# A change to a kernel

A Trainium2 kernel in Tile. Each change is traced through the code before it is run; then its result is given, and at the end why.

## The inputs

From the reference program:

~~~python
D_MODEL = 1024
BATCH = 1
SEQ = 512
DEPTH = 2
DEC_BATCH = 8
DEC_SEQ = 8
PAST_LEN = 4096
PAGE_SIZE = 128
N_EVEN = (DEPTH + 1) // 2
N_ODD = DEPTH // 2
MIX_HALF = D_MODEL // 2
A_WIDTH = MIX_HALF
CONV_W = 3
B_KDIM = 128
B_VDIM = 128
B_HEADS = MIX_HALF // B_VDIM
C_KDIM = 128
C_VDIM = 128
C_HEADS = MIX_HALF // C_VDIM
D_HDIM = 64
D_HEADS = MIX_HALF // D_HDIM
D_WIDTH = D_HEADS * D_HDIM
D_W_RANK = 64
D_A_RANK = 64
D_G_RANK = 128
D_FF = ((8 * D_MODEL // 3 + 127) // 128) * 128
N_MEM = 256
X_HEADS = 4
X_HDIM = D_MODEL // X_HEADS
CHUNK = 64
NORM_EPS = 1e-6
RWKV_GN_EPS = 64e-5
ROPE_BASE = 10000.0
EVEN_SIZES = (A_WIDTH, A_WIDTH, A_WIDTH, B_HEADS * B_KDIM, B_HEADS * B_KDIM, B_HEADS * B_VDIM, B_HEADS * B_VDIM)
C_SIZES = (C_HEADS * C_KDIM, C_HEADS * C_KDIM, C_HEADS * C_VDIM, C_HEADS * C_VDIM)
D_SIZES = (D_WIDTH, D_WIDTH, D_WIDTH, D_W_RANK, D_A_RANK, D_G_RANK)
EVEN_IN = sum(EVEN_SIZES)
C_IN = sum(C_SIZES)
D_IN = sum(D_SIZES)
ODD_IN = C_IN + D_IN
~~~

The reference program's inputs, by name, type and shape:

~~~text
x_prompt: float32 [1, 512, 1024]
x_sample: float32 [8, 8, 1024]
state_conv: float32 [1, 8, 2, 512]
state_hgrn: float32 [1, 8, 4, 128, 128]
state_ret: float32 [1, 8, 4, 128, 128]
state_rwkv: float32 [1, 8, 8, 64, 64]
state_shift: float32 [1, 8, 1792]
cache_mem_k: float32 [2, 8, 256, 4, 256]
cache_mem_v: float32 [2, 8, 256, 4, 256]
mem_prompt: float32 [1, 256, 1024]
ffn1_norm: float32 [2, 1024]
ffn1_w_gu: float32 [2, 1024, 5632]
ffn1_w_down: float32 [2, 2816, 1024]
mix_norm: float32 [2, 1024]
even_w_in: float32 [1, 1024, 3584]
even_w_out: float32 [1, 1024, 1024]
conv_w: float32 [1, 3, 512]
hgrn_lb: float32 [2, 512]
hgrn_gnorm: float32 [1, 512]
odd_w_in: float32 [1, 1024, 3840]
odd_w_out: float32 [1, 1024, 1024]
ret_gnorm: float32 [1, 512]
rwkv_mu: float32 [1, 1792]
rwkv_w0: float32 [1, 512]
rwkv_w2: float32 [1, 64, 512]
rwkv_a0: float32 [1, 512]
rwkv_a2: float32 [1, 64, 512]
rwkv_g2: float32 [1, 128, 512]
rwkv_k_k: float32 [1, 512]
rwkv_k_a: float32 [1, 512]
rwkv_r_k: float32 [1, 8, 64]
rwkv_lnx_g: float32 [1, 512]
rwkv_lnx_b: float32 [1, 512]
xattn_norm: float32 [2, 1024]
mem_norm: float32 [2, 1024]
xattn_wq: float32 [2, 1024, 1024]
xattn_wkv: float32 [2, 1024, 2048]
xattn_wo: float32 [2, 1024, 1024]
ffn2_norm: float32 [2, 1024]
ffn2_w_gu: float32 [2, 1024, 5632]
ffn2_w_down: float32 [2, 2816, 1024]
final_norm: float32 [1024]
~~~

## The kernel

This version passes the check below. Parts that the changes do not touch are left out, as marked.

~~~python
import math
from contextlib import ExitStack
import ml_dtypes
import numpy as np
import concourse.bass as bass
import concourse.tile as tile
from concourse import mybir
F32 = mybir.dt.float32
F32R = mybir.dt.float32r
U8 = mybir.dt.uint8
BF16 = mybir.dt.bfloat16
AF = mybir.ActivationFunctionType
ALU = mybir.AluOpType
AX = mybir.AxisListType
P = 128
D = 1024
KD = D // P
TP = 512
NB = 8
TS = 8
T = TP + NB * TS
TH = T // 2
FF = 2816
KF = FF // P
MEM = 256
EPS = 1e-6
GN_EPS = 64e-5
# ... lines 28 to 51 left out
def shape_constants():
# ... lines 53 to 62 left out
    for nm, C, n in (('', 128, 128), ('_s', 8, 64)):
# ... lines 64 to 81 left out
        same = (k[:, None] // C) == (k[None, :] // C)
# ... lines 83 to 96 left out
    half = 64
# ... lines 98 to 106 left out
        same = (i[:, None] // (2 * s)) == (i[None, :] // (2 * s))
        lv[:, n + 1] = same & ((i[:, None] // s) % 2 == 0) & ((i[None, :] // s) % 2 == 1)
    return out, msk, rope, lv.reshape(P, -1)
def pack(parts, dtype):
    off, w = {}, 0
    for k, v in parts.items():
        off[k] = (w, v.shape[1])
        w += v.shape[1]
    return off, np.ascontiguousarray(np.concatenate([v.astype(dtype) for v in parts.values()], 1))
def constants():
# ... lines 117 to 119 left out
    _, rblob = pack(rope, np.float32)
    return o1, o2, {'c_blob': blob, 'c_mask': mblob, 'c_rope': rblob, 'c_level': level}
COFF, MOFF, CARR = constants()
class Net:
# ... lines 124 to 127 left out
        self.wp = sb("weights", 2)
        self.kp = sb("chunks", 1)
        self.sp = sb("small", 4)
# ... lines 131 to 133 left out
        self.bufs = dict(m=7, g0=6, g1=6, t0=3, t1=3)
        self.n = 0
        self.tmp = 't'
        self.lane = 0
    def nm(self, s):
        self.n += 1
        return f"{s}{self.n}"
    def ct(self, tag, dt=F32):
        if tag in ('g', 't'):
            tag += str(self.lane)
        return self.kp.tile([P, T], dt, tag=tag, bufs=self.bufs[tag], name=self.nm(tag))
    def ct2(self, lane, dt=F32):
# ... lines 146 to 155 left out
    def small(self, w, dt=F32, tag=None, bufs=4):
        if tag == 'S0':
            return self.sp.tile([P, w], dt, tag=tag, bufs=bufs, name=self.nm("S0"))
        return self.sp.tile([P, w], dt, tag=f"{tag or 's'}_{w}_{self.lane}", bufs=bufs, name=self.nm("s"))
    def psd(self):
        return self.pd.tile([P, 2, 512], F32, tag="d", name=self.nm("pd"))
    def psm(self, lane=None):
        lane = self.lane if lane is None else lane
        return self.pm.tile([P, 512], F32, tag=f"m{lane}", bufs=2, name=self.nm("pm"))
    @staticmethod
    def v2(ap):
        return ap.rearrange("p (a n) -> p a n", a=2)
# ... lines 168 to 188 left out
    def setup_rest(self):
# ... lines 190 to 195 left out
        def rest():
# ... lines 197 to 205 left out
    def run(steps):
        for _ in steps:
            pass
    def raw(self):
        return self.wp.tile([P, 2048], F32, tag="raw", bufs=2, name=self.nm("raw"))
# ... lines 211 to 213 left out
        for i, src in enumerate(rows):
# ... lines 215 to 227 left out
    def load_vecs(self, tag, names, queue):
        nc, a = self.nc, self.a
        raw = self.ct('m')[:, :P]
# ... lines 231 to 249 left out
    def unit(self, *srcs, ksplit=False):
        nc = self.nc
        nk = srcs[0].shape[0] // P
        cols = sum(s.shape[1] for s in srcs)
        raw = self.raw()[:, :nk * cols].rearrange("p (k f) -> p k f", k=nk)
        c = 0
        for s in srcs:
            nc.sync.dma_start(raw[:, :, c:c + s.shape[1]], s.rearrange("(k p) f -> p k f", p=P))
            c += s.shape[1]
        out = []
        if ksplit:
            for k in range(0, nk, nk // 2):
                h = self.wp.tile([P, nk // 2, cols], F32R, tag="wh", bufs=3, name=self.nm("wh"))
                l = self.wp.tile([P, nk // 2, cols], F32R, tag="wl", bufs=3, name=self.nm("wl"))
                nc.scalar.copy(h, raw[:, k:k + nk // 2])
                nc.vector.tensor_sub(l, raw[:, k:k + nk // 2], h.bitcast(F32))
                out.append((h, l))
            return out
        step = 1024 // nk // P * P
        for c in range(0, cols, step):
            n = nk * step
            h = self.wp.tile([P, 1024], F32R, tag="wh", bufs=3, name=self.nm("wh"))
            l = self.wp.tile([P, 1024], F32R, tag="wl", bufs=3, name=self.nm("wl"))
            h, l = (t[:, :n].rearrange("p (k f) -> p k f", k=nk) for t in (h, l))
            nc.scalar.copy(h, raw[:, :, c:c + step])
            nc.vector.tensor_sub(l, raw[:, :, c:c + step], h.bitcast(F32))
            out += [(h[:, :, m:m + P], l[:, :, m:m + P]) for m in range(0, step, P)]
        return out
    def mm3(self, w, xin):
        nc = self.nc
        wh, wl = w
        ps = self.psd()
        nk = len(xin)
        for k, (xh, xl) in enumerate(xin):
            for w, xs in ((wh, (xh, xl)), (wl, (xh,))):
                for xi, x in enumerate(xs):
                    for hf in range(2):
                        nc.tensor.matmul(
                            ps[:, hf, :TH], w[:, k], x[:, hf * TH:(hf + 1) * TH],
                            start=(k == 0 and w is wh and xi == 0), stop=(k == nk - 1 and w is wl))
        return ps[:, :, :TH]
    TOKENS_EARLY, TOKENS_LATE = ('B11', 'T1', 'B21', 'T4'), ('T2', 'B22', 'T3')
    def product(self, ps, w, x, more=False):
        (wh, wl), (xh, xl) = w, x
        n = wh.shape[1]
        for j in range(n):
            for i, (a, b) in enumerate(((wh, xh), (wh, xl), (wl, xh))):
                self.nc.tensor.matmul(ps, a[:, j], b[:, j], start=(not more and j + i == 0),
                                      stop=(j == n - 1 and i == 2), skip_group_check=more)
    def token_forms(self, c, name, base, late):
        nc = self.nc
        if c == 0:
            self.xf, self.late = {}, []
            for f in self.TOKENS_EARLY + self.TOKENS_LATE:
                h, l = (self.kp.tile([P, 2 * T], F32R, tag="y", bufs=6, name=self.nm("y")) if f in self.TOKENS_LATE else
                        self.kp.tile([P, 2 * T], F32R, tag=f"x{i}", bufs=4, name=self.nm("x")) for i in range(2))
# ... lines 306 to 309 left out
        (x11, x12), (x21, x22) = ((self.xT[:, k, :TH], self.xT[:, k, TH:]) for k in (c - 1, c))
        g1, g2 = self.vec(name, base + c - 1), self.vec(name, base + c)
        ta, tb = self.v2(self.ct('g1')), self.v2(self.ct('t0'))
        t1, t2, t4, t3 = ta[:, 0], ta[:, 1], tb[:, 0], tb[:, 1]
        def put(f, src, g):
            h, l = (t[:, j] for t in self.xf[f])
            if g is None:
                nc.scalar.copy(h, src)
                nc.vector.tensor_sub(l, src, h.bitcast(F32))
            else:
                nc.scalar.activation(h, src, AF.Identity, scale=g)
                nc.vector.scalar_tensor_tensor(l, src, g, h.bitcast(F32), ALU.mult, ALU.subtract)
        nc.vector.tensor_sub(t1, x12, x11)
        put('B11', x11, g1)
        nc.scalar.activation(t1, t1, AF.Identity, scale=g1)
        put('T1', t1, None)
        put('B21', x21, g2)
        nc.vector.scalar_tensor_tensor(t2, x22, g2, t1, ALU.mult, ALU.subtract)
        nc.vector.scalar_tensor_tensor(t4, x21, g2, t2, ALU.mult, ALU.subtract)
        put('T4', t4, None)
        def rest():
            put('T2', t2, None)
            put('B22', x22, g2)
            nc.vector.scalar_tensor_tensor(t3, x11, g1, t2, ALU.mult, ALU.subtract)
            put('T3', t3, None)
        self.late.append(rest)
        if c == KD - 1 or not late:
            for r in self.late:
                r()
            self.late = []
    def split(self, x, tag='y'):
        if tag == 'y':
            t = self.pair(F32R)
            h, l = t[:, 0], t[:, 1]
        else:
            h, l = self.ct(tag, F32R), self.ct(tag, F32R)
        self.nc.scalar.copy(h, x)
        self.nc.vector.tensor_sub(l, x, h.bitcast(F32))
        return h, l
    def norm_chunk(self, c, name, base, squares=True, late=False):
# ... lines 350 to 352 left out
        if c == 0:
            self.xn = []
            self.acc = self.kp.tile([P, T], F32, tag="acc", bufs=1, name=self.nm("acc"))
        if name[:3] == 'ffn':
            self.token_forms(c, name, base, late)
        elif name != 'final_norm':
# ... lines 359 to 362 left out
            self.xn.append((h, l))
        else:
# ... lines 365 to 368 left out
            self.xn.append(h)
        if squares:
            self.square(c, nc.vector if name == 'final_norm' and c == KD - 1 else nc.gpsimd)
    def square(self, c, eng):
# ... lines 373 to 375 left out
        if c:
            eng.tensor_add(self.acc, self.acc, sq)
    TOK = (0, 128, 256, 384, 448)
    def token_sums(self, sq, rhs):
        g = rhs.shape[1]
        ps = self.psm()
        for i, t0 in enumerate(self.TOK):
            self.nc.tensor.matmul(ps[:, i * g:(i + 1) * g], sq[:, t0:t0 + P], rhs)
        return ps[:, :5 * g]
    def inv_rms(self, sq, rhs, scale, eps):
        ps = self.token_sums(sq, rhs)
        rs = self.small(ps.shape[1])
        self.rsqrt(rs, ps, scale, eps)
        return rs
    def rsqrt(self, rs, x, scale, eps):
        nc = self.nc
        w = x.shape[1]
        ms, st, t = (self.small(w, tag=n, bufs=2) for n in ("ms", "st", "nt"))
        if scale is None:
            nc.vector.tensor_scalar(ms, x, 1e-24, None, ALU.max)
            nc.scalar.activation(st, ms, AF.Sqrt)
        else:
            nc.scalar.activation(st, x, AF.Sqrt, scale=scale, bias=eps)
            nc.vector.tensor_scalar(ms, x, scale, eps, ALU.mult, ALU.add)
        nc.vector.reciprocal(rs, st)
        nc.vector.tensor_mul(t, rs, rs)
        nc.vector.tensor_mul(t, t, ms)
        nc.vector.tensor_scalar(t, t, -0.5, 1.5, ALU.mult, ALU.add)
        nc.vector.tensor_mul(rs, rs, t)
    def inv_rms_all(self, sq, lhsT, scale, eps, out, t, paired=False):
        nc = self.nc
        if paired:
            ps = self.psd()
            ps = [ps[:, 0], ps[:, 1]]
        else:
            ps = [self.psm(), self.psm()]
        half = [slice(0, TH), slice(TH, T)]
        for hf, hs in enumerate(half):
            nc.tensor.matmul(ps[hf][:, :TH], lhsT, sq[:, hs])
        for hf, hs in enumerate(half):
            nc.scalar.activation(t[:, hs], ps[hf][:, :TH], AF.Ln, scale=scale, bias=self.eps[:, int(eps != EPS):][:, :1])
        nc.scalar.activation(out, t, AF.Exp, scale=-0.5)
        nc.vector.scalar_tensor_tensor(t, out, -0.5 * scale, out, ALU.mult, ALU.mult)
        for hf, hs in enumerate(half):
            nc.vector.scalar_tensor_tensor(t[:, hs], ps[hf][:, :TH], eps / scale, t[:, hs], ALU.add, ALU.mult)
        nc.vector.scalar_tensor_tensor(out, t, 1.5, out, ALU.add, ALU.mult)
        return out
    def norm_finish(self, paired=False):
        self.rstd = self.kp.tile([P, T], F32, tag="rstd", bufs=1, name=self.nm("rstd"))
        self.inv_rms_all(self.acc, self.cst('one').to_broadcast([P, P]), 1.0 / D, EPS, self.rstd, self.tt(),
                         paired)
    def ffn(self, l, which, nxt, begin=None, then=None):
# ... lines 428 to 478 stand in the diff
        x.update(self.xf)
        st.emit()
    def col_scale(self, ps):
        t = self.tt()
        self.nc.vector.tensor_mul(self.v2(t), ps, self.v2(self.rstd))
        return t
    def half_tanh(self, ps):
        nc = self.nc
        z, t = self.tt(), self.tt()
        nc.vector.tensor_mul(self.v2(z), ps, self.v2(self.rstd_h))
        nc.scalar.activation(t, z, AF.Tanh)
        return z, t
    def silu_of(self, ps):
        z, t = self.half_tanh(ps)
        out = self.ct('m')
        self.nc.vector.scalar_tensor_tensor(out, t, 1.0, z, ALU.add, ALU.mult)
        return out
    def half_rstd(self):
        self.rstd_h = self.kp.tile([P, T], F32, tag="acc", bufs=1, name=self.nm("rh"))
        self.nc.scalar.mul(self.rstd_h, self.rstd, 0.5)
    def token_major(self, x, tag, scale=None, sample=True):
        nc = self.nc
        ps = self.psm()
        if not isinstance(x, list):
            x = [x[:, c * P:min(T, (c + 1) * P)] for c in range(5)]
        for c in range(4):
            if isinstance(x[c], tuple):
                for r, half in enumerate(x[c]):
                    nc.tensor.matmul(ps[r * 64:(r + 1) * 64, c * P:(c + 1) * P], half, self.ident)
            else:
                nc.tensor.transpose(ps[:, c * P:(c + 1) * P], x[c], self.ident)
        v = self.ct(tag)
        if scale is None:
            nc.scalar.copy(v[:, :TP], ps)
# ... lines 513 to 515 left out
    def token_major_s(self, x, scale=None):
        nc = self.nc
        ps = self.psm()
        nc.tensor.transpose(ps[:64, :P], x, self.ident)
        v = self.small(P, tag="tok", bufs=3)
        if scale is None:
            nc.scalar.copy(v[:64], ps[:64, :P])
# ... lines 523 to 525 left out
    def linear_heads(self, h, att, atts, qh, ktok, kstok, vtok, vstok, dec, dec_s, s_in, s_out, p_out):
        nc = self.nc
        o = self.ct('g')
        S = None
        for c in range(4):
# ... lines 531 to 535 left out
            nc.scalar.copy(o[:, cs], ps[:, :P])
            pu = self.psm()
            nc.tensor.matmul(pu[:, :P], ktok[:, cs], vtok[:, cs])
            Sn = self.small(P, tag="S", bufs=2)
            if c == 0:
                nc.vector.tensor_copy(Sn, pu[:, :P])
            else:
                nc.vector.scalar_tensor_tensor(Sn, S, dec(c), pu[:, :P], ALU.mult, ALU.add)
            S = Sn
        nc.sync.dma_start(p_out, S)
        s0 = []
        for hf in range(2):
            s0.append(self.small(512, tag="S0", bufs=2).rearrange("p (b v) -> p b v", b=4))
            nc.sync.dma_start(s0[hf], s_in[hf * 4:(hf + 1) * 4].rearrange("b k v -> k b v"))
        ps = self.psm()
        nc.tensor.matmul(ps[:, :64], vstok[:64], atts[:64])
        pi = self.psm()
        for b in range(NB):
            nc.tensor.matmul(pi[:, b * TS:(b + 1) * TS], s0[b // 4][:, b % 4], qh[:, TP + b * TS:TP + (b + 1) * TS])
        nc.scalar.copy(o[:, TP:], ps[:, :64])
        nc.vector.tensor_add(o[:, TP:], o[:, TP:], pi[:, :64])
        shp = [64, 4, P]
        for hf in range(2):
            bs = slice(hf * 4, (hf + 1) * 4)
            vm = self.ct('g')[:64, :512].rearrange("p (b v) -> p b v", b=4)
# ... lines 561 to 564 left out
            if isinstance(dec_s, float):
                nc.gpsimd.tensor_scalar(s0[hf], s0[hf], dec_s, None, ALU.mult)
            else:
                nc.gpsimd.tensor_mul(s0[hf], s0[hf], dec_s[:, bs].unsqueeze(2).to_broadcast([P, 4, P]))
            sv = s0[hf].rearrange("p b v -> p (b v)")
            nc.vector.tensor_add(sv, sv, pu)
            nc.sync.dma_start(s_out[bs].rearrange("b k v -> k b v"), s0[hf])
        return o
    def head_norm(self, o, gn, sg):
        nc = self.nc
        sq = self.ct('g')
        nc.scalar.activation(sq, o, AF.Square)
        rs = self.inv_rms_all(sq, self.cst('one').to_broadcast([P, P]), 1.0 / P, EPS, self.ct('g'), self.tt())
        nc.vector.scalar_tensor_tensor(o, o, gn, rs, ALU.mult, ALU.mult)
        nc.vector.tensor_mul(sg, o, sg)
        return sg
    def gla(self, h, q, f, k, vt):
        nc, a, o_ = self.nc, self.a, self.o
        vtok, vstok = vt
        R, att = self.ct('g'), self.ct('g')
        for li in range(8):
            s = LEVELS[li - 1] if li else 0
            n = T if s <= 4 else TP
            if li:
                w = lambda t: t[:, :n].rearrange("p (b two s) -> p b two s", two=2, s=s)
                Z = self.ct('g')
                zv, qv, kv, fv, rv = w(Z), w(q), w(k), w(f), w(R)
                nc.vector.tensor_mul(zv[:, :, 1], qv[:, :, 1], fv[:, :, 1])
                if s == 1:
                    nc.scalar.copy(zv[:, :, 0], kv[:, :, 0])
                else:
                    nc.vector.tensor_mul(zv[:, :, 0], kv[:, :, 0], rv[:, :, 0])
# ... lines 597 to 614 left out
            if li:
                shp = [P, n // (2 * s), s]
                if s == 1:
                    nc.scalar.activation(rv[:, :, 1], fv[:, :, 0], AF.Copy, scale=0.0, bias=1.0)
                    nc.scalar.copy(rv[:, :, 0], fv[:, :, 1])
# ... lines 620 to 629 left out
    def even_mixer(self, filler, nxt):
        nc, a, o = self.nc, self.a, self.o
        self.tmp = 't'
# ... lines 633 to 638 left out
        mx, e0, e1, c1, c0 = (lb[:, i] for i in range(5))
# ... lines 640 to 651 left out
        def proj(h):
            self.lane = h % 2
            uf, uq = self.unit(col(4, h), col(3, h))
            _, t = self.half_tanh(self.mm3(uf, xn))
# ... lines 656 to 671 left out
        self.lane = 1
# ... lines 673 to 675 left out
        st = self.vec('state_conv', 0, 64).rearrange("p (b t c) -> p b t c", b=NB, t=2)
# ... lines 677 to 702 left out
        ps = self.psm()
# ... lines 704 to 709 left out
        self.lane = 0
        self.out_proj(w_out[:512], [y_a[c] for c in range(4)], None)
        p = proj(3)
        self.lane = 0
# ... lines 714 to 716 left out
        self.lane = 0
# ... lines 718 to 722 left out
        for c0 in range(0, D, cols):
# ... lines 724 to 747 left out
        ps = self.psm()
# ... lines 749 to 761 left out
    def shift_mix(self, ps, ci, dst):
# ... lines 763 to 767 left out
        st = self.vec('state_shift', 0, 112).rearrange("p (b c) -> p b c", b=NB)
# ... lines 769 to 771 left out
            dst = self.kp.tile([P, T], F32, tag="rstd", bufs=1, name="sgd")
# ... lines 773 to 778 left out
        for hf in range(2):
# ... lines 780 to 796 left out
        for hs, ps in self.halves(self.cst('bo64'), sq):
# ... lines 798 to 812 left out
        for hs, ps in self.halves(wa[:64], self.la[:64]):
            nc.scalar.activation(lw[:, hs], ps, AF.Tanh, scale=0.5, bias=self.lh[:, j:j + 1])
        nc.vector.tensor_scalar(lw, lw, LOG_DECAY / 2, LOG_DECAY / 2, ALU.mult, ALU.add)
        for hs, ps in self.halves(wa[64:], self.la[64:]):
# ... lines 817 to 831 left out
        for hf in range(2):
# ... lines 833 to 839 left out
        for hs, ps in self.halves(self.cst('bo64'), bonus):
# ... lines 841 to 845 left out
        return dict(ar=ar, ars=ars, tb=a, tk=tk, v=v, bonus=bonus, E=E)
# ... lines 847 to 856 left out
    def by_token(self, x, dst, last=None):
        nc = self.nc
        ps = self.psm()
# ... lines 860 to 874 left out
    def blocks(self, A, X, work):
        nc = self.nc
        B, Y, tmp = work[:72, :256], work[:72, 256:512], work[:72, 512:]
# ... lines 878 to 901 left out
    def inverse(self, A, diag, X, XT, Y):
        nc = self.nc
        c8 = lambda t: t[:, :TP].rearrange("p (c i) -> p c i", i=64)
        full = lambda t: lambda c, q: t[:, c * 64:(c + 1) * 64]
        half = lambda t: lambda c, q: t[q.start // 64][:, c * 64:(c + 1) * 64]
        m4 = self.cst('b16')
        for par, (q, eng) in enumerate(zip(self.Q, (nc.vector, nc.gpsimd))):
# ... lines 909 to 931 left out
    def delta(self, j, d):
# ... lines 933 to 938 left out
        S = self.slots
# ... lines 940 to 962 left out
        kt, vp, bt, at = S('x3'), [S('x4'), d['v']], S('t1'), S('t2')
        vt = lambda c, q: vp[q.start // 64][:, c * 64:(c + 1) * 64]
        full = lambda t, c: t[:, c * 64:(c + 1) * 64]
# ... lines 966 to 969 left out
        ps = self.psm()
# ... lines 971 to 977 left out
        ps = self.pairs(8, lambda c, q: (full(kt, c), vt(c, q)), self.psm())
# ... lines 979 to 982 left out
        XT, Y = [S('x1'), S('x3')], S('x5')
        half = lambda t, c, q: t[q.start // 64][:, c * 64:(c + 1) * 64]
        self.inverse(Aab, diag, X, XT, Y)
        U, W = [S('g2'), S('t2')], [S('x2'), S('x5')]
        def split_heads(dst, last):
            def put(cs, ps):
                for par, q in enumerate(Q):
                    nc.scalar.copy(last(par)[q] if cs.start else dst[par][q, cs], ps[q])
# ... lines 991 to 997 left out
        for c in range(8):
# ... lines 999 to 1010 left out
            nxt = Z[:, (c + 1) * 64:(c + 2) * 64]
# ... lines 1012 to 1019 left out
        ps = self.psm()
# ... lines 1021 to 1025 left out
        ps = self.psm()
# ... lines 1027 to 1034 left out
        ps = self.pairs(1, lambda _, q: (ut[:, 64:], self.ident[:, q]), self.psm())
        for par, q in enumerate(Q):
            nc.vector.tensor_add(U[par][q, TP:], U[par][q, TP:], ps[q])
        ps = self.psm()
# ... lines 1039 to 1042 left out
        ps = self.psm()
        shp = [64, NB, 64]
        for n, (lhs, src, x) in enumerate(((k8, vp, S('x1')), (bt[:, TP:], U, S('x3')))):
# ... lines 1046 to 1055 left out
        ps = self.psm()
# ... lines 1057 to 1064 left out
    def delta_out(self, j, d):
# ... lines 1066 to 1070 left out
        for hs, ps in self.halves(self.cst('bo64'), o):
# ... lines 1072 to 1074 left out
        rs = self.inv_rms_all(sq, self.cst('bo64'), 1.0 / 64, GN_EPS, S('x1'), S('x2'))
# ... lines 1076 to 1078 left out
        for hs, ps in self.halves(g2, self.sgd):
            nc.vector.tensor_mul(y[:, hs], o[:, hs], ps)
        return y
    def odd_mixer(self, filler, nxt):
        nc, a, o = self.nc, self.a, self.o
        self.tmp = 't'
        self.lane = 0
# ... lines 1086 to 1099 left out
        raw, ds, yd = {}, {}, {}
        self.slot = [{}, {}]
# ... lines 1102 to 1120 left out
        def gate():
            ug, = self.unit(w_in[:, 3712:3840])
            self.sgd = self.shift_mix(self.mm3(ug, xn), 13, None)
            nc.scalar.activation(self.sgd, self.sgd, AF.Tanh, scale=0.5)
            nc.vector.tensor_scalar(self.sgd, self.sgd, 0.5, 0.5, ALU.mult, ALU.add)
            ps = self.psm()
            nc.tensor.transpose(ps[:126, :P], self.sh, self.ident)
            sht = self.small(P, tag="tok", bufs=3)
            nc.scalar.copy(sht[:126], ps[:126, :P])
            nc.sync.dma_start(o['shift_p'][0, 0].rearrange("(c p) -> c p", p=P), sht[:14])
            nc.sync.dma_start(o['shift_s'][0].rearrange("b (c p) -> (b c) p", p=P), sht[14:126])
# ... lines 1132 to 1139 left out
        self.lane = 0
# ... lines 1141 to 1147 left out
        self.lane = 0
# ... lines 1149 to 1164 left out
        self.lane = 0
# ... lines 1166 to 1168 left out
    def mem_stats(self):
        nc = self.nc
        raw = self.raw()
# ... lines 1172 to 1174 left out
        parts = self.small(4)
# ... lines 1176 to 1183 left out
    def wkv(self, l):
        nc, a, o = self.nc, self.a, self.o
        raw = self.raw()
# ... lines 1187 to 1205 left out
        for u in range(8):
            parts = self.unit(w[:, u * 256:(u + 1) * 256], ksplit=True)
            st = self.small(512, tag="st", bufs=1)
            ps = self.psd()
            for k in range(KD):
                wh, wl = (t[:, k % 4] for t in parts[k // 4])
# ... lines 1212 to 1223 left out
    def load_keys(self, src):
        raw = self.raw().rearrange("p (m d) -> p m d", m=2)
# ... lines 1226 to 1234 left out
    def keys_T(self, raw, tag, split=False):
        nc = self.nc
        out = []
        for g in range(2):
# ... lines 1239 to 1245 left out
            if split:
                lo = [self.ct('t1', F32R)[:, :512] for _ in range(2)] if g else [
                    t for w in [self.wp.tile([P, 1024], F32R, tag=tag, bufs=3, name=self.nm("kl"))]
# ... lines 1249 to 1251 left out
                out.append((kt, lo))
            else:
                nc.scalar.copy(kt[:, :512], ps[:, 0])
                nc.vector.tensor_copy(kt[:, 512:], ps[:, 1])
                out.append(kt)
        if split:
            return lambda h, d: (out[d][0][:, h * MEM:(h + 1) * MEM], out[d][1][h // 2][:, h % 2 * MEM:(h % 2 + 1) * MEM])
        return lambda h, d: out[d][:, h * MEM:(h + 1) * MEM]
    def exps(self, ps, dst):
        nc = self.nc
        mx, sm, r = self.small(1, tag="mx"), self.small(1, tag="sm"), self.small(1, tag="r")
        nc.vector.tensor_reduce(mx, ps, AX.X, ALU.max, negate=True)
        nc.scalar.activation(dst, ps, AF.Exp, bias=mx, accum_out=sm)
        nc.vector.reciprocal(r, sm)
        return r
    def split_to(self, h, l, ps):
        self.nc.scalar.copy(h, ps)
        self.nc.vector.tensor_sub(l, ps, h.bitcast(F32))
    def xattn(self, l, nxt):
        nc, a, o = self.nc, self.a, self.o
        self.tmp = 't'
        self.lane = 0
        self.norm_finish()
        rs = self.ct('t')
        nc.scalar.mul(rs, self.rstd, 1.0 / 16)
        q = []
        qs = self.ct('t')[:, :512].rearrange("p (c t) -> p c t", c=KD)
        for m0 in range(0, KD, 2):
            u = self.unit(a['xattn_wq'][l][:, m0 * P:(m0 + 2) * P])
            for j in range(2):
                t = self.ct('g')
                nc.vector.tensor_mul(self.v2(t), self.mm3(u[j], self.xn), self.v2(rs))
                nc.gpsimd.tensor_copy(qs[:, m0 + j], t[:, TP:])
                q.append([x[:, :TP] for x in self.two(m0 < 6)])
                self.split_to(*q[-1], t[:, :TP])
        kt = self.keys_T(self.load_keys(o['mem_k_p'][l, 0]), "wl", True)
        raw = self.load_keys(o['mem_v_p'][l, 0])
        v = []
        for m in range(2):
            v.append([self.ct2(m, F32R)[:, :, :512] for _ in range(2)])
            self.split_to(*v[m], raw[:, m].rearrange("p (g d) -> p g d", g=2))
        pairs = ((0, 0), (0, 1), (1, 0))
        out = {}
        def prompt_head(h):
            self.lane = 0
            pr = [self.ct('g')[:, :512].rearrange("p (t m) -> p t m", t=2) for _ in range(2)]
# ... lines 1298 to 1306 left out
            for m in range(2):
# ... lines 1308 to 1310 left out
                pT.append([self.ct('g', F32R)[:, :TP], self.ct('t', F32R)[:, :TP]])
                self.split_to(*pT[m], ps)
            for d in range(2):
# ... lines 1314 to 1319 left out
                out[c] = self.two(h > 0) if c != 1 else (self.ct('m', F32R), self.ct('g1', F32R))
                self.split_to(*(t[:, :TP] for t in out[c]), ps)
        so = []
        def sample_group(b):
            self.lane = 1
            g, j = divmod(b, 4)
            ks = self.keys_T(self.load_keys(a['cache_mem_k'][l, b]), "wh")
# ... lines 1327 to 1332 left out
            pr = self.ct('g')
# ... lines 1334 to 1338 left out
            nc.scalar.copy(pr[:, MEM:2 * MEM], ps[:, :MEM])
# ... lines 1340 to 1346 left out
            if j == 0:
                so.append(self.small(512, tag="S0", bufs=2)[:, :MEM])
                nc.vector.tensor_scalar(so[g], ps, r, None, ALU.mult)
            else:
                nc.vector.scalar_tensor_tensor(so[g], ps, r, so[g], ALU.mult, ALU.add)
# ... lines 1352 to 1355 left out
        self.lane = 1
        for g in range(2):
# ... lines 1358 to 1360 left out
            for c in range(KD):
# ... lines 1362 to 1364 left out
        self.lane = 0
        xs = [out[c] for c in range(KD)]
        for m0 in range(0, KD, 2):
            u = self.unit(a['xattn_wo'][l][:, m0 * P:(m0 + 2) * P])
            for j in range(2):
                self.add_x(m0 + j, self.mm3(u[j], xs), 1.0)
                nxt(m0 + j)
    def add_x(self, c, ps, s):
        x = self.v2(self.xT[:, c])
        self.nc.vector.scalar_tensor_tensor(x, ps, s, x, ALU.mult, ALU.add)
    def norm_all(self, name, base):
        for c in range(KD):
            self.norm_chunk(c, name, base, False)
        for c in range(KD):
            self.square(c, self.nc.gpsimd if c % 3 == 1 else self.nc.vector)
    def finish(self):
        nc, o = self.nc, self.o
        self.lane = 0
        rs = self.inv_rms(self.acc, self.cst('one'), 1.0 / D, self.eps[:, 0:1])
        for i, t0 in enumerate((0, 128, 256, 384, 512)):
            n = min(P, T - t0)
            col = rs[:, i:i + 1]
            if i in (2, 3):
                self.lane = 3 - i
                ps = [self.psm(), self.psm()]
            else:
                ps = self.psd()
                ps = [ps[:, 0], ps[:, 1]]
            for c in range(KD):
                nc.tensor.transpose(ps[c // 4][:n, (c % 4) * P:(c % 4 + 1) * P], self.xn[c][:, t0:t0 + n], self.ident)
            y = self.ct2(i % 2)[:, :, :512] if i < 4 else self.raw()[:, :D].rearrange("p (a d) -> p a d", a=2)
            if n == 64:
                half = self.small(1)
                nc.vector.tensor_copy(half[:64], col[64:])
                col = half
            nc.scalar.activation(y[:n, 0], ps[0][:n], AF.Identity, scale=col[:n])
            nc.vector.tensor_scalar(y[:n, 1], ps[1][:n], col[:n], None, ALU.mult)
            dst = o['y_prompt'][0, t0:t0 + n] if n == P else o['y_sample'].rearrange("b t d -> (b t) d")
            nc.sync.dma_start(dst.rearrange("p (a d) -> p a d", a=2), y[:n])
RING = ('wh', 'wl')
# ... lines 1405 to 1416 stand in the diff
        raw = self.net.raw()[:, :nk * 256].rearrange("p (k f) -> p k f", k=nk)
# ... lines 1418 to 1501 stand in the diff
        r = fn(*args)
        for i in list(block[n:]):
            e = str(i.engine)
            if 'SP' in e:
                continue
            p = self.last.get(e)
            if p is not None:
                self.tc.add_manual_dep(i, p, mybir.DependencyInfo(mybir.DependencyClass.NoSync,
                                                                  mybir.DependencyReason.DATA), reason="stream order")
# ... lines 1511 to 1563 stand in the diff
        after = lambda name, l: lambda c: n.norm_chunk(c, name, l * KD)
        n.setup()
        n.ffn(0, 1, after('mix_norm', 0), lambda: n.norm_all('ffn1_norm', 0), n.setup_rest)
        n.even_mixer(lambda: n.wkv(0), after('xattn_norm', 0))
        n.xattn(0, lambda c: n.norm_chunk(c, 'ffn2_norm', 0, late=True))
        n.ffn(0, 2, after('ffn1_norm', 1))
        n.ffn(1, 1, after('mix_norm', 1))
        n.odd_mixer(lambda: n.wkv(1), after('xattn_norm', 1))
        n.xattn(1, lambda c: n.norm_chunk(c, 'ffn2_norm', KD, late=True))
        n.ffn(1, 2, after('final_norm', 0))
        n.finish()
def kernel(**inputs):
    import concourse.bacc as bacc
    from concourse.bass_utils import run_bass_kernel_spmd
    nc = bacc.Bacc("TRN2", target_bir_lowering=False, num_devices=1)
    arrays = {k: np.ascontiguousarray(inputs[k]) for k in IN_SHAPES}
    arrays.update(CARR)
    a = {k: nc.dram_tensor(k, v.shape, mybir.dt.from_np(v.dtype), kind="ExternalInput").ap() for k, v in arrays.items()}
    o = {k: nc.dram_tensor(k, s, F32, kind="ExternalOutput").ap() for k, s in OUT_SHAPES.items()}
    with tile.TileContext(nc) as tc:
        network(tc, a, o)
    r = run_bass_kernel_spmd(nc, [arrays], core_ids=[0]).results[0]
    return tuple(r[k] for k in OUT_SHAPES)
~~~

## The check

Each version is built for the chip and then run in the instruction-level simulator with its race detector on. The run must end, and the outputs must be finite and agree with the reference within bounds. A version can fail by a data race, a semaphore race, a deadlock, NaN or inf, wrong values, a read of memory that it has not written, or a refusal by the build. The simulator fills memory that was never written with NaN and refuses most reads of bytes that still belong to an earlier tile. Tile gives a tile its slot at its first write; tiles of one tag take their slots in the order in which the code first writes them, while other ready work may be reordered; a deadlock over slots is found when the kernel is built. The race detector takes semaphore waits and drains, with what follows from them, as order. Queue order serves between TensorE's matmuls and transposes, except in the row-tile case below; on another engine it does not order a compute instruction's write after an earlier compute instruction's read, whatever the distance. It also counts as data races, when nothing orders them, two engines on one PSUM bank and 32-partition quadrant, reads included; two matmuls from different row tiles of one tiling mode into one bank and quadrant; and two Pool instructions in which different Q7 cores both read or both write the same 16 partitions, the cores being counted from each operand's start partition. A wait on an engine's compute instruction covers its earlier compute instructions. Most reads of SBUF or PSUM bytes last written under another tensor's name are refused, padding included.

## Change 1, to the kernel above

~~~diff
--- before.py
+++ after.py
@@ -428,51 +428,60 @@
         nc = self.nc
         gu, dn = self.a[f'ffn{which}_w_gu'][l], self.a[f'ffn{which}_w_down'][l]
         st = Stream(self)
-        rest = []
+        x, rest = {}, []
         def loads():
             rest.append(then())
         def finish():
             st.pin(self.norm_finish, True)
             self.tmp = 'g'
-        x = {}
-        parts = [(0, 6), (6, 12), (12, 18), (18, 22)]
-        for pi, (c0, c1) in enumerate(parts):
+        tags = iter(('m', 'm', 'g1', 'm', 'm', 'g1') * 4)
+        def gate_up(m0, hid, downs):
+            z = []
+            half = lambda n, t: self.v2(z[n])[:, t]
+            rs = lambda t: self.v2(self.rstd)[:, t]
+            def gate(n, t, a, b, s):
+                if not z:
+                    z.extend(self.ct('g') for _ in range(2))
+                if b is None:
+                    nc.vector.tensor_mul(half(n, t), a, rs(t))
+                else:
+                    nc.vector.tensor_add(half(n, t), a, b)
+                    nc.vector.tensor_mul(half(n, t), half(n, t), rs(t))
+            def gated():
+                for t in z:
+                    nc.scalar.activation(t, t, AF.Silu)
+                for t in z:
+                    nc.gpsimd.tensor_mul(t, t, self.rstd)
+            def up(n, t, a, b, s):
+                if b is None:
+                    nc.vector.tensor_mul(half(n, t), a, half(n, t))
+                else:
+                    nc.vector.tensor_add(s, a, b)
+                    nc.vector.tensor_mul(half(n, t), s, half(n, t))
+            def done():
+                for t in z:
+                    hid.append(self.split(t, next(tags)))
+            hooks = {}
+            if m0 == 0:
+                hooks = {1: finish, 6: loads} if then else {1: finish}
+            st.seven(gu[:, m0 * P:(m0 + 2) * P], x, gate, gated, 3, 10, downs[0], hooks)
+            st.seven(gu[:, (KF + m0) * P:(KF + m0 + 2) * P], x, up, done, 5, 9, downs[1],
+                     {6: lambda: rest.pop()()} if then and m0 == 2 else {})
+        def down(c0, c1, hid, last):
+            def add(m, ps):
+                self.add_x(m, ps, 0.5)
+                return (lambda: nxt(m)) if last else None
+            return [st.full(dn[c0 * P:c1 * P, m * P:(m + 1) * P], hid, c1 - c0, m, add) for m in range(KD)]
+        parts = [(0, 2), (2, 6), (6, 10), (10, 14), (14, 18), (18, 22)]
+        left = []
+        for c0, c1 in parts:
             hid = []
+            at = [{5: 1}, {1: 1, 4: 1}, {1: 1, 4: 1}, {0: 1, 2: 1, 4: 1}] if left else [{}, {}]
+            at = [{k: [left.pop(0) for _ in range(n)] for k, n in d.items()} for d in at]
             for m0 in range(c0, c1, 2):
-                z = []
-                def gate(n, t, a, b, s=None, z=z):
-                    if not z:
-                        z += [self.ct('g') for _ in range(2)]
-                    zv = self.v2(z[n])[:, t]
-                    if b is None:
-                        nc.vector.tensor_mul(zv, a, self.v2(self.rstd)[:, t])
-                    else:
-                        (nc.gpsimd if n and t else nc.vector).tensor_add(zv, a, b)
-                        nc.gpsimd.tensor_mul(zv, zv, self.v2(self.rstd)[:, t])
-                def gated(z=z):
-                    for t in z:
-                        nc.scalar.activation(t, t, AF.Silu)
-                    for t in z:
-                        nc.gpsimd.tensor_mul(t, t, self.rstd)
-                def up(n, t, a, b, s=None, z=z):
-                    zv = self.v2(z[n])[:, t]
-                    if b is None:
-                        nc.vector.tensor_mul(zv, a, zv)
-                    else:
-                        eng = nc.gpsimd if n and t else nc.vector
-                        eng.tensor_add(s, a, b)
-                        eng.tensor_mul(zv, s, zv)
-                def done(z=z, hid=hid):
-                    for t in z:
-                        hid.append(self.split(t, 'm' if len(hid) < 3 else 'g1'))
-                st.seven(gu[:, m0 * P:(m0 + 2) * P], x, gate, gated, 3, 10, {1: finish} if m0 == 0 else {})
-                st.seven(gu[:, (KF + m0) * P:(KF + m0 + 2) * P], x, up, done, 5, 9,
-                         ({6: loads} if m0 == 0 else {6: lambda: rest.pop()()} if m0 == 2 else {}) if then else {})
-            for m0 in range(0, KD, 2):
-                def add(j, ps, m0=m0, last=pi == len(parts) - 1):
-                    self.add_x(m0 + j, ps, 0.5)
-                    return (lambda: nxt(m0 + j)) if last else None
-                st.full(dn[c0 * P:c1 * P, m0 * P:(m0 + 2) * P], hid, c1 - c0, add, first=m0 == 0)
+                gate_up(m0, hid, at[m0 - c0:m0 - c0 + 2])
+            left = down(c0, c1, hid, c1 == KF)
+        st.tail(left, 2)
         st.prime()
         if begin:
             begin()
@@ -1405,12 +1414,24 @@
 class Stream:
     def __init__(self, net):
         self.net, self.nc, self.tc = net, net.nc, net.tc
-        self.jobs, self.units = [], []
-        self.last, self.nform = {}, 0
-    def unit(self, src, first):
-        u = dict(src=src, first=first)
-        self.units.append(u)
-        return u
+        self.forms, self.entries, self.units, self.downs = [], [], [], []
+        self.last, self.waiting, self.pending = {}, [], []
+    def form(self, src, tag):
+        net = self.net
+        nj = src.shape[1]
+        t = net.wp.tile([P, 2, nj * P], F32R, tag=tag, bufs=3, name=net.nm("wf"))
+        h, l = (t[:, i].rearrange("p (j f) -> p j f", j=nj) for i in range(2))
+        self.nc.scalar.copy(h, src)
+        self.nc.vector.tensor_sub(l, src, h.bitcast(F32))
+        return h, l
+    def entry(self, form, run, hook=None):
+        if 'n' not in form:
+            form.update(n=len(self.forms), tag=RING[len(self.forms) % 2])
+            self.forms.append(form)
+        form['last'] = len(self.entries)
+        self.entries.append(dict(form=form, run=run, hook=hook, posts=self.pending))
+        self.pending = []
+        return len(self.entries) - 1
     def load(self, u):
         src = u['src']
         nk = src.shape[0] // P
@@ -1418,84 +1439,90 @@
         self.nc.sync.dma_start(raw, src.rearrange("(k p) f -> p k f", p=P))
         u['raw'] = raw
     def sums(self, u, step):
-        nc, net = self.nc, self.net
+        net, eng = self.net, self.nc.gpsimd
         v = u['raw'].rearrange("p (j two) f -> p two j f", two=2)
         a11, a12, a21, a22 = v[:, 0, :, :P], v[:, 1, :, :P], v[:, 0, :, P:], v[:, 1, :, P:]
-        f = u['forms']
+        f = u['parts']
         if step == 0:
             f.update(zip((0, 2, 3), (a11, a12, a22)))
         n = (1, 4, 5, 6)[step]
         f[n] = net.ct('t1' if step else 'g')[:, :512].rearrange("p (j f) -> p j f", f=P)
         if n == 1:
-            nc.gpsimd.tensor_add(f[n], a21, a22)
+            eng.tensor_add(f[n], a21, a22)
         else:
-            x, y = {4: (f[1], a11), 5: (a12, f.get(4)), 6: (a21, a11)}[n]
-            nc.gpsimd.tensor_sub(f[n], x, y)
-    def form(self, src, tag):
-        net = self.net
-        nj = src.shape[1]
-        t = net.wp.tile([P, 2, 512], F32R, tag=tag, bufs=3, name=net.nm("wf"))
-        h, l = (t[:, i, :nj * P].rearrange("p (j f) -> p j f", j=nj) for i in range(2))
-        self.nc.scalar.copy(h, src)
-        self.nc.vector.tensor_sub(l, src, h.bitcast(F32))
-        return h, l
-    def seven(self, src, x, put, done, early, late, then):
+            eng.tensor_sub(f[n], *{4: (f[1], a11), 5: (a12, f.get(4)), 6: (a21, a11)}[n])
+    def seven(self, src, x, put, done, early, late, downs, hooks):
         nc, net = self.nc, self.net
-        u = self.unit(src, len(self.jobs))
-        u.update(steps=0, forms={})
+        u = dict(src=src, steps=0, parts={}, first=len(self.forms))
+        self.units.append(u)
         d = {}
         bank = lambda n, lane: d.setdefault(n, (net.psm(lane) if lane < 2 else net.psd()[:, 0])[:, :TH])
-        def tmp():
-            if 'p1' not in d:
-                s = net.v2(net.ct('t0'))
-                d['p1'], d['u2'] = s[:, 0], s[:, 1]
-                s = net.v2(net.ct('t0'))
-                d['p5'], d['u3'] = s[:, 0], s[:, 1]
         def p1():
-            tmp()
+            s, s_ = (net.v2(net.ct('t0')) for _ in range(2))
+            d.update(p1=s[:, 0], u2=s[:, 1], p5=s_[:, 0], u3=s_[:, 1])
             nc.scalar.copy(d['p1'], d['a'])
-        def u3():
-            nc.vector.tensor_add(d['u3'], d['c'], d['u2'])
+        posts = [(1, p1), (2, lambda: nc.scalar.copy(d['p5'], d['d'])),
+                 (early, lambda: put(0, 0, d['a'], None, None)),
+                 (5, lambda: nc.vector.tensor_add(d['u2'], d['b'], d['p1'])),
+                 (6, lambda: put(0, 1, d['d'], d['u2'], d['p1'])),
+                 (7, lambda: nc.vector.tensor_add(d['u3'], d['c'], d['u2'])),
+                 (7, lambda: put(1, 0, d['e'], d['u3'], d['u2'])),
+                 (7, lambda: put(1, 1, d['p5'], d['u3'], d['p5'])), (late, done)]
         order = [('B11', 'a', 0), ('T1', 'd', 0), ('B21', 'a', 0), ('T4', 'e', 1), ('T2', 'b', 1), ('B22', 'd', 0),
                  ('T3', 'c', 2)]
-        posts = {1: [p1], 2: [lambda: nc.scalar.copy(d['p5'], d['d'])],
-                 5: [lambda: nc.vector.tensor_add(d['u2'], d['b'], d['p1'])],
-                 6: [lambda: put(0, 1, d['d'], d['u2'], d['p1'])],
-                 7: [u3, lambda: put(1, 1, d['p5'], d['u3'], d['p5']), lambda: put(1, 0, d['e'], d['u3'], d['u2'])]}
-        posts[late] = [done]
-        posts.setdefault(early, []).append(lambda: put(0, 0, d['a'], None))
+        self.waiting = [(q - 7, fn) for q, fn in self.waiting]
+        self.waiting += posts
         for i, (f, b, lane) in enumerate(order):
-            def run(w, i=i, f=f, b=b, lane=lane):
+            def run(w, f=f, b=b, lane=lane):
                 more = b in d
                 net.product(bank(b, lane), w, x[f], more)
-            tag = RING[self.nform % 2]
-            self.nform += 1
-            self.jobs.append(dict(make=lambda i=i, t=tag: self.form(u['forms'][i], t), tags=(tag,), run=run,
-                                  posts=posts if i == 0 else {}, unit=u, then=then.get(i)))
-    def full(self, src, xin, nk, add, first):
+            form = dict(make=lambda tag, i=i: self.form(u['parts'][i], tag))
+            e = self.entry(form, run, hooks.get(i))
+            self.entries[e]['posts'] += [fn for q, fn in self.waiting if q == i]
+            self.waiting = [(q, fn) for q, fn in self.waiting if q != i]
+            for job in downs.get(i, ()):
+                self.place(job)
+    def full(self, src, xin, nk, m, add):
         nc, net = self.nc, self.net
-        u = self.unit(src, len(self.jobs))
-        for j in range(2):
-            d = {}
-            def make(j=j):
-                src = u['raw'][:, :, j * P:(j + 1) * P]
-                h, l = (net.wp.tile([P, 1024], F32R, tag=tag, bufs=3, name=net.nm("wf"))[:, :nk * P]
-                        .rearrange("p (j f) -> p j f", j=nk) for tag in RING)
-                nc.scalar.copy(h, src)
-                nc.vector.tensor_sub(l, src, h.bitcast(F32))
-                return h, l
-            def run(w, k0=0, k1=nk, d=d):
-                if not k0:
-                    d['ps'] = net.psd()
-                ps = d['ps']
-                for k in range(k0, k1):
-                    (wh, wl), (xh, xl) = w, xin[k]
-                    for i, (a, b) in enumerate(((wh, xh), (wh, xl), (wl, xh))):
-                        for hf in range(2):
-                            nc.tensor.matmul(ps[:, hf, :TH], a[:, k], b[:, hf * TH:(hf + 1) * TH],
-                                             start=(k + i == 0), stop=(k == nk - 1 and i == 2))
-            self.jobs.append(dict(make=make, tags=RING, run=run, unit=u, then=None, part=first, nk=nk,
-                                  posts={1: [lambda j=j, d=d: add(j, d['ps'][:, :, :TH])]}))
+        d = dict(src=src)
+        def make(tag):
+            return self.form(d['raw'], tag)
+        def run(w, k0=0, k1=nk):
+            if not k0:
+                d['ps'] = net.psd()
+            ps, wh, wl = d['ps'], *w
+            for k in range(k0, k1):
+                xh, xl = xin[k]
+                for i, (a, b) in enumerate(((wh, xh), (wh, xl), (wl, xh))):
+                    for hf in range(2):
+                        nc.tensor.matmul(ps[:, hf, :TH], a[:, k], b[:, hf * TH:(hf + 1) * TH],
+                                         start=(k + i == 0), stop=(k == nk - 1 and i == 2))
+        return dict(d=d, form=dict(make=make, down=d), run=run, add=lambda: add(m, d['ps'][:, :, :TH]))
+    def load_down(self, d):
+        nk = d['src'].shape[0] // P
+        t = self.net.small(512, tag="S0", bufs=2)[:, :nk * P].rearrange("p (k f) -> p k f", k=nk)
+        self.nc.sync.dma_start(t, d['src'].rearrange("(k p) f -> p k f", p=P))
+        d['raw'] = t
+    def place(self, job):
+        self.downs.append(job['d'])
+        self.entry(job['form'], job['run'])
+        self.pending.append(job['add'])
+    def tail(self, jobs, mid):
+        for job in jobs[:2]:
+            e = self.entry(job['form'], lambda w, r=job['run']: r(w, 0, mid))
+            self.downs.append(job['d'])
+        self.entries[e]['posts'] += [fn for _, fn in sorted(self.waiting, key=lambda p: p[0])]
+        for job in jobs[:2]:
+            self.entry(job['form'], lambda w, r=job['run']: r(w, mid))
+        for job in jobs[2:]:
+            self.downs.append(job['d'])
+            self.entry(job['form'], job['run'])
+        e = len(self.entries) - len(jobs)
+        for i, job in enumerate(jobs):
+            if i < len(jobs) - 1:
+                self.entries[e + i + 1]['posts'].append(job['add'])
+            else:
+                self.final = job['add']
     def pin(self, fn, *args):
         block = self.nc.cur_bb.bb.instructions
         n = len(block)
@@ -1511,53 +1538,44 @@
             self.last[e] = i.name
         return r
     def prime(self):
-        self.made, self.nload = [], 0
+        self.nmade = self.nload = self.ndown = 0
         self.make(0)
     def make(self, running):
-        jobs, units, made = self.jobs, self.units, self.made
-        while len(made) < len(jobs) and all(
-                sum(t in x['tags'] for x in jobs[running:len(made) + 1]) <= 3 for t in RING):
-            j = len(made)
+        forms, units = self.forms, self.units
+        while self.nmade < len(forms):
+            j = self.nmade
+            if sum(f['tag'] == forms[j]['tag'] and f['last'] >= running for f in forms[:j]) >= 3:
+                break
             while self.nload < len(units) and (self.nload < 2 or j >= units[self.nload - 1]['first']):
                 self.load(units[self.nload])
                 self.nload += 1
+            while self.ndown < len(self.downs) and (
+                    self.ndown < 2 or 'made' in self.downs[self.ndown - 2]) and self.near(j):
+                self.load_down(self.downs[self.ndown])
+                self.ndown += 1
             for u in units[:self.nload]:
-                while u.get('steps', 4) < 4 and u['first'] - 3 + u['steps'] <= j:
+                while u['steps'] < 4 and u['first'] - 3 + u['steps'] <= j:
                     self.pin(self.sums, u, u['steps'])
                     u['steps'] += 1
-            made.append(self.pin(jobs[j]['make']))
+            forms[j]['w'] = self.pin(forms[j]['make'], forms[j]['tag'])
+            if 'down' in forms[j]:
+                forms[j]['down']['made'] = True
+            self.nmade += 1
+    def near(self, j):
+        return any(f.get('down') is self.downs[self.ndown] for f in self.forms[j:j + 9])
     def emit(self):
-        jobs, made = self.jobs, self.made
-        n, k, due = len(jobs), 0, []
-        def post(k):
-            now = sorted((p for p in due if p[0] <= k), key=lambda p: p[0])
-            due[:] = [p for p in due if p[0] > k]
-            for _, fn in now:
+        def post(fns):
+            for fn in fns:
                 after = self.pin(fn)
                 if callable(after):
                     after()
-        def add(k):
-            due.extend((k + off, fn) for off, fns in jobs[k]['posts'].items() for fn in fns)
-        while k < n:
-            job = jobs[k]
-            if job.get('part'):
-                mid = max(1, job['nk'] - 2)
-                for g in range(2):
-                    self.pin(jobs[k + g]['run'], made[k + g], 0, mid)
-                    post(k + 2 * g)
-                for g in range(2):
-                    self.pin(jobs[k + g]['run'], made[k + g], mid, job['nk'])
-                    add(k + g)
-                k += 1
-            else:
-                self.pin(job['run'], made[k])
-                add(k)
-            post(k)
-            if job['then']:
-                job['then']()
+        for k, e in enumerate(self.entries):
+            self.pin(e['run'], e['form']['w'])
+            post(e['posts'])
+            if e['hook']:
+                e['hook']()
             self.make(k)
-            k += 1
-        post(n + 9)
+        post([self.final])
 def network(tc, a, o):
     with ExitStack() as ctx:
         n = Net(ctx, tc, a, o)
~~~

### Trace

1. The diff, in order:
 - `ffn`: parts become (0,2),(2,6),…,(18,22). `gate`/`up` move from GpSimd to VectorE. Hidden splits take tags from `iter(('m','m','g1','m','m','g1')*4)`. Down jobs of one part are spread over the next part's units through `at`, and `st.tail(left, 2)` closes the stream.
 - `Stream.__init__`, `form`, `entry`: forms and entries become separate lists. A form uses one ring tag, `wh` or `wl`, bufs=3, as `[P, 2, nj*P]`.
 - `sums`: same arithmetic, dict renamed to `parts`.
 - `seven`: posts are carried in `self.waiting` as (q, fn), and downs are placed after entry i.
 - `full`, `load_down`, `place`, `tail`: a down is one 128-column block, its raw weights in tag `S0` (bufs=2), its PSUM from `psd()`.
 - `make`, `near`, `emit`: ring count by `last`, down loads two ahead, posts attached to entries.

2. Is every form's source loaded before `make`? For a down form, `near(j)` covers j..j+8, and the guard is `self.ndown < 2 or 'made' in self.downs[self.ndown - 2]`. Down n's raw loads once down n-2 is made, always true when form n is reached. `S0` tiles are 512 wide and `nk*P` is 256 or 512. This closes. `seven` sources keep the two-unit rule with `raw` bufs=2.

3. Does the ring hold? Forms alternate tags by `len(self.forms) % 2`. `make` breaks at three live forms of a tag with `last >= running`. After entry k, `make(k)` still counts k as live, so about six forms exist ahead of the TensorE position. A form is 2*4*128*4 = 4096 bytes for nj=4, the size of the `[P,1024]` tiles used elsewhere with these tags.

4. Scratch in `seven`: `put(1, 0, d['e'], d['u3'], d['u2'])` overwrites u2 after u3 was computed from it; `put(1, 1, d['p5'], d['u3'], d['p5'])` adds in place; `put(0,1)` uses p1 after u2 was formed. In `gate`, one PSUM operand at most enters each add. These are legal. u3 runs before both puts, in the order listed. Numerically it matches the old formulas.

5. PSUM: a and d in lane 0, e and b in lane 1, c on `psd()`. a is read at q=3 or 5, d at 6, so the next unit's a (entry 0) and d (entry 1) find banks. c is opened at entry 6 and read at the next unit's entry 0. A down placed after entry 4 has its `add` posted on entry 5. The count of `pd` slots is on a line left out; at most one down and one c are held near each other.

6. z in `g0` (6 slots): a gate's z is first written at entry 3, while the previous up's `done` has q=9, which becomes 2 in the next unit. So the previous z is read just before the new one is written.

7. Hidden tiles: how many `m` slots are needed? `split(t, tag)` with tag `m` takes two tiles: `h, l = self.ct(tag, F32R), self.ct(tag, F32R)`. Slots: `self.bufs = dict(m=7, g0=6, g1=6, t0=3, t1=3)`. Tags by chunk:
 - 0 m, 1 m
 - 2 g1, 3 m, 4 m, 5 g1
 - 6 m, 7 m, 8 g1, 9 m.

8. When does `done` fire? An up unit has late=9; `self.waiting = [(q - 7, fn) ...]` in the following `seven` gives 2. So chunks m0, m0+1 are split after entry 2 of the next gate unit.
 - Chunks 0,1: four `m` tiles.
 - Chunks 2,3: after entry 2 of gate(4): `m` holds 0,1,3 = 6 tiles. Fits.
 - Chunks 4,5: after entry 2 of gate(6). Part 0's downs are spread as {5:1},{1:1,4:1},{1:1,4:1},{0:1,2:1,4:1}, that is 1+2+2+3 = 8, the last after entry 4 of up(4). So chunks 0,1 are free by then, and `m` holds 3,4 = 4 tiles.
 - Chunks 6,7: after entry 2 of gate(8).

9. Are chunks 3,4 free by that last point? Part 1's downs go: gate(6) 1, up(6) 2, gate(8) after entries 1 and 4, up(8) three. At gate(8) entry 2 only 1+2+1 = 4 of eight have run. Each down loops `for k in range(k0, k1): xh, xl = xin[k]` over all four chunks of the part, both halves. So 3h,3l,4h,4l are all needed until the eighth down, after entry 4 of up(8). Adding 6h,6l,7h,7l makes 8 live `m` tiles against 7 slots. The eighth, 7l, is written by `self.nc.vector.tensor_sub(l, x, h.bitcast(F32))`.

10. Could that write merely be delayed past the downs? `pin` gives each instruction a dependency on the last pinned one of its engine, so every later VectorE instruction of the stream follows the write of 7l. The fifth to eighth downs need forms whose low half is a VectorE `tensor_sub(l, src, …)` in `form`. Could the eighth down's form be made already? From gate(8) entry 2 to that down come gate(8) entries 3 to 6, up(8) entries 0 to 4 and three other downs: 12 entries between. By step 3 only about six forms stand ahead. So its form comes later on VectorE than 7l.

11. Cycle: 7l waits for a release of an `m` slot; the first `m` slots to be released (3h or any other) wait for the eighth part-1 down's matmuls, since chunks 6,7 are read later still; those matmuls wait for that form's VectorE subtraction; that subtraction is ordered after 7l. Could a different slot help? `g1` has 6 slots and holds 2,5 = 4 tiles, but tags do not share slots. Any foreign `m` user could only take slots away.

12. Does an earlier fault pre-empt it? Part 0 has `left` empty, `at=[{},{}]`, and is sound by steps 2 to 6. `tail`: with 8 jobs, the last 8 entries start at job 0's second half, and `add` is posted one entry later; consistent. New engine operands are legal: VectorE reads PSUM, GpSimd touches only SBUF.

13. Weighing: the shortage is fixed by counts and happens in the first `ffn` call on every schedule. Six consecutive chunks with pattern m,m,g1 always contain four m pairs, 8 tiles for 7 slots. No value or race fault was found ahead of it. Forecast: the build finds a slot deadlock on tag `m`.

Verdict before the run: it deadlocks (chance of passing: 6 in 100).

### Result

The version deadlocked.

~~~text
DeadlockException: Deadlock detected!
Tile s3179_20765 (needed by I-20766, InstDMACopy from kernel.py::753) is waiting for a slot of tag 'wa_128_0' of pool 'small' (bufs=1); all of that tag's slots are held by s3057_20049.
Tile s3240_21123 (needed by I-21124, InstDMACopy from kernel.py::753) is waiting for a slot of tag 'wa_128_1' of pool 'small' (bufs=1); all of that tag's slots are held by s3118_20407.
Tile s976_6383 (needed by I-6385, InstTensorCopy from kernel.py::696) is waiting for a slot of tag 'ext_80_1' of pool 'small' (bufs=1); all of that tag's slots are held by s965_6210.
Tile raw351_2101 (needed by I-2102, InstDMACopy from kernel.py::1439) is waiting for a slot of tag 'raw' of pool 'weights' (bufs=2); all of that tag's slots are held by raw289_1664, raw322_1872.
Tile S0328_1920 (needed by I-1921, InstDMACopy from kernel.py::1504) is waiting for a slot of tag 'S0' of pool 'small' (bufs=2); all of that tag's slots are held by S0297_1731, S0309_1821.
Tile t1323_1874 (needed by I-1875, InstTensorTensor from kernel.py::1453) is waiting for a slot of tag 't1' of pool 'chunks' (bufs=3); all of that tag's slots are held by t1290_1666, t1310_1823, t1317_1851.
Tile m316_1847 (needed by I-1849, InstTensorTensor from kernel.py::347) is waiting for a slot of tag 'm' of pool 'chunks' (bufs=7); all of that tag's slots are held by m195_1078, m196_1079, m252_1432, m253_1433, m313_1842, m314_1843, m315_1846.
Tile wf335_1979 (needed by I-1980, InstTensorCopy from kernel.py::1424) is waiting for a slot of tag 'wl' of pool 'weights' (bufs=3); all of that tag's slots are held by wf318_1853, wf326_1892, wf331_1940.
If the tiles on a line above must be live at the same time, raise bufs= for their tag or give some of them another tag.
  line 1601, in kernel: with tile.TileContext(nc) as tc:
~~~

## Trying a fix

Steps 9 to 11 found it: m316, the low half of chunk 7 (kernel.py::347), waits while m195, m196, m252, m253, m313, m314, m315 fill the 7 slots. A repair must give each six live chunks three pairs per tag; `g1` has room.

~~~diff
--- before.py
+++ after.py
@@ -435,5 +435,5 @@
             st.pin(self.norm_finish, True)
             self.tmp = 'g'
-        tags = iter(('m', 'm', 'g1', 'm', 'm', 'g1') * 4)
+        tags = iter(('m', 'm') + ('m', 'g1') * 9 + ('m', 'm'))
         def gate_up(m0, hid, downs):
             z = []
~~~

Live windows 2-7, 6-11, 10-15 and 14-19 each hold three pairs per tag: 6 of 7 `m`, 6 of 6 `g1`. Chunks 0-3 and 18-21 still have three `m` pairs and one `g1` pair, so the neighbouring norms find the same room. The other waits listed follow from the stalled streams. The risk is `g1` without a spare slot, and the tail, where two downs and `c` compete for `psd` slots until `u3` runs; neither appears to close a cycle. Chance of passing: 77 in 100.

The patched version passed the check.

The run confirms the forecast: with the new tag order the kernel builds and passes, so the waits listed beside `m` went with that stop; it was not run on a chip. The patch cures the fault by regrouping the hidden chunks and keeps the down jobs spread over the next part's units. It gives up none of the change and adds no buffer; the printed lines show no other place that needs the same mend. The try's "must" holds only while the chunks keep to these two tags, their `bufs` and this spread of the downs. Its room for the neighbouring norms and for the `psd` tiles in `tail` rests on lines of `norm_chunk` and of the pools that are left out; the passing run bears it out.

## Why change 1 failed

The rule: tiles of one tag that are live together in code order may not outnumber its `bufs`, unless the write that waits can be overtaken by the reads that free a slot. `pin` rules that out here. This comes from the code's counts and the message. The earlier kernel placed at most three chunks of a part on each tag and emitted all its downs before the next part.

On a chip. The build stops while the instructions are being ordered, so no program exists and nothing reaches a chip.

The trace in hindsight. The forecast was right. Steps 7 to 11 decided it. Step 3's "about six forms exist ahead" is one too many, and step 10 repeats it with "only about six forms stand ahead". `make(k)` counts form k while it is live, and three per tag gives forms k to k+5, so five ahead. The twelve intervening entries still exceed that. Step 5 left the number of `pd` slots open because its line is left out; the patched version keeps those lines and passes. Its "at most one down and one c" is false for `tail`: the last unit's c is read only in the posts of the second down's first half, so in code order two downs have been opened on `psd()` by then. Step 12 found no earlier fault, and the message names none.

To carry over. When a change spreads a part's consumers over the next part's producers, count the tiles of each tag live at the worst point, two per split chunk, against `bufs`. Then check whether the blocked write stands ahead, in pinned engine order or by another dependency, of work the releasing reads need.
